# A change to a kernel

A Trainium2 kernel in raw Bass. Each change is traced through the code before it is run; then its result is given, and at the end why.

## The inputs

From the reference program:

~~~python
D_MODEL = 1024
BATCH = 1
SEQ = 512
DEPTH = 2
HEAD_DIM = 64
QBLOCK = 128
N_A = 8
N_B = 8
N_B_KV = 2
WINDOW = 128
N_C = 8
N_IDX = 8
D_IDX = 32
TOPK_MAX = 256
N_D = 8
Q_LORA = 256
KV_LORA = 128
QK_NOPE = 64
QK_ROPE = 32
V_DIM = 64
ROPE_THETA = 10000.0
REL_BUCKETS = 32
REL_MAX_EXACT = 16
REL_MAX_DIST = 128
REL_SLOTS = N_B + N_C
D_FF = 4 * D_MODEL
EPS = 1e-6
EVEN_SIZES = (N_A * HEAD_DIM, N_A * HEAD_DIM, N_A * HEAD_DIM, N_A,
              N_B * HEAD_DIM, N_B_KV * HEAD_DIM, N_B_KV * HEAD_DIM)
EVEN_IN = sum(EVEN_SIZES)
EVEN_OUT = N_A * HEAD_DIM + N_B * HEAD_DIM
ODD_SIZES = (N_C * HEAD_DIM, HEAD_DIM, HEAD_DIM,
             N_IDX * D_IDX, D_IDX, N_IDX,
             Q_LORA, KV_LORA, QK_ROPE)
ODD_IN = sum(ODD_SIZES)
ODD_OUT = N_C * HEAD_DIM + N_D * V_DIM
kernel_name = "hybrid_fox_swa_dsa_mla_trunk"
_drawn_inputs = setup_inputs
def setup_inputs(seed: int = 0) -> dict:
    key = jax.random.key(seed)
    ks = jax.random.split(key, 20)
    NE = (DEPTH + 1) // 2
    NO = DEPTH // 2
    f32 = jnp.float32
    def nrm(k, shape, fan_in):
        return jax.random.normal(k, shape, f32) * (fan_in ** -0.5)
    def gain(k, shape):
        return 1.0 + 0.02 * jax.random.normal(k, shape, f32)
    return {
        "x": jax.random.normal(ks[0], (BATCH, SEQ, D_MODEL), f32),
        "norm_mix_e": gain(ks[1], (NE, D_MODEL)),
        "w_in_e": nrm(ks[2], (NE, D_MODEL, EVEN_IN), D_MODEL),
        "b_forget": 2.0 + 0.5 * jax.random.normal(ks[3], (NE, N_A), f32),
        "sink_logits": 0.5 * jax.random.normal(ks[4], (NE, N_B), f32),
        "w_out_e": nrm(ks[5], (NE, EVEN_OUT, D_MODEL), EVEN_OUT),
        "norm_mix_o": gain(ks[6], (NO, D_MODEL)),
        "w_in_o": nrm(ks[7], (NO, D_MODEL, ODD_IN), D_MODEL),
        "norm_cq": gain(ks[8], (NO, Q_LORA)),
        "norm_ckv": gain(ks[9], (NO, KV_LORA)),
        "w_uq": nrm(ks[10], (NO, Q_LORA, N_D * (QK_NOPE + QK_ROPE)), Q_LORA),
        "w_ukv": nrm(ks[11], (NO, KV_LORA, N_D * (QK_NOPE + V_DIM)), KV_LORA),
        "w_out_o": nrm(ks[12], (NO, ODD_OUT, D_MODEL), ODD_OUT),
        "norm_mlp": gain(ks[13], (DEPTH, D_MODEL)),
        "w_mlp1": nrm(ks[14], (DEPTH, D_MODEL, D_FF), D_MODEL),
        "w_mlp2": nrm(ks[15], (DEPTH, D_FF, D_MODEL), D_FF),
        "rel_bias": 0.5 * jax.random.normal(ks[16], (REL_BUCKETS, REL_SLOTS), f32),
        "norm_final": gain(ks[17], (D_MODEL,)),
    }
def setup_inputs(seed=0):
    import zlib
    import numpy as np
    out = dict(_drawn_inputs(seed))
    spreads = {}
    factors = {'norm_mix_e': 4.436,
     'sink_logits': 8.0,
     'norm_mix_o': 5.97,
     'norm_cq': 8.0,
     'norm_ckv': 8.0,
     'norm_final': 2.868}
    for name, (base, spread) in spreads.items():
        noise = np.random.default_rng([zlib.crc32(name.encode()), seed]).standard_normal(out[name].shape)
        drawn = base * np.exp(spread * noise) if base else spread * noise
        out[name] = __import__('jax').numpy.asarray(drawn.astype(out[name].dtype))
    for name, factor in factors.items():
        out[name] = (out[name] * factor).astype(out[name].dtype)
    return out
~~~

## The kernel

This version passes the check below. Parts that the changes do not touch are left out, as marked.

~~~python
from contextlib import ExitStack
import numpy as np
import concourse.bass as bass
from concourse import mybir
F32 = mybir.dt.float32
F32R = mybir.dt.float32r
BF16 = mybir.dt.bfloat16
ALU = mybir.AluOpType
ACT = mybir.ActivationFunctionType
AX = mybir.AxisListType
P = 128
D = 1024
KT = D // P
S = 512
NQ = S // P
DFF = 4 * D
GROUPS = DFF // D
EPS = 1e-6
NEG = -1e30
TAKEN = -3e38
HD = 64
NH = 8
W = 128
# ... lines 24 to 30 stand in the diff
BUCKETS, MAX_EXACT, MAX_DIST = 32, 16, 128
EVEN_IN, ODD_IN = 2312, 1352
C_LEN, B_LEN = S + P - 1, 2 * W + P - 1
def shape_constants():
    def bucket(n):
        nf = np.float32(max(n, MAX_EXACT)) / np.float32(MAX_EXACT)
        large = MAX_EXACT + int(np.float32(np.log(nf)) / np.float32(np.log(MAX_DIST / MAX_EXACT))
                                * np.float32(BUCKETS - MAX_EXACT))
        return n if n < MAX_EXACT else min(large, BUCKETS - 1)
    onehot = np.zeros((BUCKETS + 1, 1024), np.float32)
    for i in range(C_LEN):
        dist = S - 1 - i
        onehot[bucket(dist) if dist >= 0 else BUCKETS, i] = 1
    for i in range(B_LEN):
        dist = 2 * W - 1 - i
        onehot[bucket(dist) if 0 <= dist < W else BUCKETS, C_LEN + i] = 1
    ident = np.eye(P, dtype=np.float32)
    hot = np.zeros((P, NH), np.float32)
    for q in range(4):
        hot[32 * q:32 * q + NH] = np.eye(NH)
    pos = np.arange(S, dtype=np.float32)
    inv = (np.float32(10000.0) ** (-np.arange(0, ROPE, 2, dtype=np.float32) / np.float32(ROPE))).astype(np.float32)
    ang = inv[:, None] * pos[None, :]
    cos, sin = np.cos(ang).astype(np.float32), np.sin(ang).astype(np.float32)
    rope = np.zeros((P, S), np.float32)
    rope[0:64] = 1
    rope[64:96] = np.concatenate([cos, cos])
    rope[96:128] = np.concatenate([-sin, sin])
    causal = np.where(np.arange(P)[None, :] <= np.arange(P)[:, None], 0, NEG).astype(np.float32)
    fixed = np.concatenate([ident, hot, ident[::-1], causal], axis=1)
    return {"c_onehot": onehot, "c_fixed": np.ascontiguousarray(fixed), "c_rope": rope}
N_CONST = 14
NORMS = ("mix_e", "mlp0", "mix_o", "cq", "ckv", "mlp1", "final")
NORM_TILES = (KT, KT, KT, 2, 1, KT, KT)
SQ_BEFORE = {k: sum(NORM_TILES[:i]) for i, k in enumerate(NORMS)}
ADD_BEFORE = {k: sum(NORM_TILES[:i]) - i for i, k in enumerate(NORMS)}
XG_BEFORE = {"mix_e": 0, "mlp0": KT, "mix_o": 2 * KT, "mlp1": 3 * KT, "final": 4 * KT}
def slab_plan():
# ... lines 69 to 71 left out
    odd = [("nar", 896), ("qi0", 640), ("qi1", 768), ("cq0", 936), ("cq1", 1064), ("ckv", 1192), ("kv", 512)] \
        + [(f"qc{i}", P * i) for i in range(4)]
    return even, odd
EVEN, ODD = slab_plan()
# ... lines 76 to 78 left out
N_IN1 = N_MLP0 + 2 * KT * GROUPS
N_OUT1 = N_IN1 + len(ODD)
N_MLP1 = N_OUT1 + KT
N_END = N_MLP1 + 2 * KT * GROUPS
NAR = N_IN1
GAIN = {"mix_e": 0, "mlp0": 8, "mix_o": 16, "mlp1": 24, "final": 32, "cq": 40, "ckv": 42}
N_GAIN = 43
def trunk(nc, x, norm_mix_e, w_in_e, b_forget, sink_logits, w_out_e, norm_mix_o, w_in_o, norm_cq, norm_ckv,
          w_uq, w_ukv, w_out_o, norm_mlp, w_mlp1, w_mlp2, rel_bias, norm_final,
          c_onehot, c_fixed, c_rope, out):
    with ExitStack() as ctx:
# ... lines 90 to 102 left out
        rstd_q = sb("rstd_q", [P, S])
# ... lines 104 to 113 left out
        rope = sb("rope", [P, S])
# ... lines 115 to 161 left out
        cq = (tiles(2), tiles(2))
        ckv = (take(S), take(S))
# ... lines 164 to 177 left out
        qc_raw = [rope[:, :], strip_raw[:, 0, :], strip_raw[:, 1, :], rstd[:, :]]
# ... lines 179 to 181 left out
        g_rows = rstd_q[0:N_GAIN, 0:P]
        table = rstd_q[0:BUCKETS + 1, P:P + 2 * NH]
        w_scaled = rstd_q[0:N_IDX, :]
# ... lines 185 to 198 left out
        slab_done = sem("slab_done")
        slab_taken = sem("slab_taken")
# ... lines 201 to 211 left out
        spread_done = sem("spread_done")
        norm_ready = sem("norm_ready")
# ... lines 214 to 277 left out
        def weights_of(n):
# ... lines 279 to 285 left out
            if N_IN1 <= n < N_OUT1:
                return block(w_in_o[0], ODD[n - N_IN1][1])
            return block(w_out_o[0], P * (n - N_OUT1))
# ... lines 289 to 328 left out
        def out_order(first):
            return list(range(KT)) if first == 0 else [4, 5, 6, 7, 0, 1, 2, 3]
        def head_steps(first, last):
            return range(first - (4 if attention(first) == "D" else 3), last)
        def latent(first, j):
            return first == 2 * NH <= j < 3 * NH
# ... lines 335 to 347 left out
        def _(sp):
# ... lines 349 to 396 left out
            for key, src in (("mix_e", norm_mix_e[0]), ("mlp0", norm_mlp[0]), ("mix_o", norm_mix_o[0]),
                             ("mlp1", norm_mlp[1]), ("final", norm_final), ("cq", norm_cq[0]), ("ckv", norm_ckv[0])):
# ... lines 399 to 405 left out
            sp.dma_start(rope[:, :], c_rope).then_inc(consts_loaded, 16)
# ... lines 407 to 425 left out
            for n in range(N_IN1, N_OUT1 + 4):
# ... lines 427 to 430 left out
            for n in range(N_OUT1 + 4, N_MLP1):
# ... lines 432 to 440 left out
        def _(pe):
# ... lines 442 to 459 left out
            def slab_tiles(n, ks, whole):
                pe.wait_ge(w_hi, n + 1)
                pe.wait_ge(w_lo, n + 1)
                for k in ks:
                    cols = slice(P * k, P * (k + 1))
                    last = product(pj(n)[:, :], (wh[:, n % 2, cols], wl[:, n % 2, cols]), (xh[:, k, :], xl[:, k, :]),
                                   start=k == whole[0], stop=k == whole[-1])
                if ks[-1] == whole[-1]:
                    last.then_inc(slab_done, 1)
            def sum_squares(norm):
                if norm == "ckv":
                    pe.wait_ge(norm_ready, NORMS.index(norm))
                    pe.wait_ge(sq_ready, SQ_BEFORE[norm] + 1)
                else:
                    pe.wait_ge(sq_added, ADD_BEFORE[norm] + NORM_TILES[NORMS.index(norm)] - 1)
                for a in range(NQ):
                    last = mm(bank[0][:, a:a + 1], sqsum[:, P * a:P * (a + 1)], ones[:, 0:1], start=True, stop=True)
                last.then_inc(sum_ready, 1)
            def spread(norm):
                pe.wait_ge(diag_ready, NORMS.index(norm) + 1)
                mm(bank[0][:, :], ones[:, :], sq[:, 0, :], start=True, stop=True).then_inc(spread_done, 1)
            def turn_values(n, b):
                pe.wait_ge(slab_taken, n + 1)
# ... lines 483 to 486 left out
            def mlp_group(n0, H0, norm, g):
                base = n0 + 16 * g
                for s in range(2 * KT):
                    n = base + s
                    pe.wait_ge(slab_taken, n - 3)
                    if s < KT:
                        wait = (lambda k: pe.wait_ge(xg_lo, XG_BEFORE[norm] + k + 1)) if s == 0 else None
                        part = {0: lambda: sum_squares(norm), 1: lambda: spread(norm)}.get(s) if isinstance(g, int) else None
# ... lines 495 to 564 left out
            def turn_probs(j):
                slot = j % 2
                if j == 0:
                    pe.wait_ge(slab_taken, N_OUT0)
                if j == 2 * NH:
                    pe.wait_ge(slab_taken, N_OUT1)
# ... lines 571 to 575 left out
                for i, (kt, b, col, q0, nq) in enumerate(parts):
                    if (i == 0 or parts[i - 1][1] != b):
                        before = [x for x in range(j) if x // (2 * NH) == j // (2 * NH) and any(bb == b for bb, _ in pt_banks(x))]
                        if before:
                            x = before[-1]
                            k = [bb for bb, _ in pt_banks(x)].index(b)
# ... lines 582 to 596 left out
            def values(j):
# ... lines 598 to 600 left out
                for i, (kt, b, col, q0, nq) in enumerate(pt_parts(j)):
                    k = [bb for bb, _ in pt_banks(j)].index(b)
# ... lines 603 to 613 left out
            def latent_query(h):
# ... lines 615 to 619 left out
                if h == 2:
                    pe.wait_ge(slab_taken, N_OUT1)
                for k in range(2):
                    last = product(latent_banks(h)[0][:, :],
                                   (wuq[0][:, k, P * h:P * (h + 1)], wuq[1][:, k, P * h:P * (h + 1)]),
                                   (cq[0][:, k, :], cq[1][:, k, :]), start=k == 0, stop=k == 1)
                last.then_inc(dq_ready, 1)
            def latent_key(h):
                if h == 0:
                    pe.wait_ge(norm_ready, NORMS.index("ckv") + 1)
                if h >= 2:
                    pe.wait_ge(dq_taken, 2 * h + 1)
                product(latent_banks(h)[1][0:64, :], (wuk[0][:, HD * h:HD * (h + 1)], wuk[1][:, HD * h:HD * (h + 1)]),
                        ckv).then_inc(dq_ready, 1)
            def heads(first, last, steps):
                for s in steps:
                    if first <= s + 2 < last:
                        scores(s + 2)
                    if latent(first, s + 4):
                        latent_query((s + 4) % NH)
                    if first <= s:
                        values(s)
                    if first <= s + 1 < last:
                        turn_probs(s + 1)
                    if latent(first, s + 4):
                        latent_key((s + 4) % NH)
            def out_projection(n0, first, last):
                order = out_order(first)
                pe.wait_ge(o_lo, last - 2)
                slab_tiles(n0, order[:-1], order)
# ... lines 650 to 652 left out
                if early:
                    slab_tiles(n0 + 1, order[:early], order)
                pe.wait_ge(o_lo, last)
                slab_tiles(n0, order[-1:], order)
                slab_tiles(n0 + 1, order[early:], order)
                for n in range(n0 + 2, n0 + KT):
                    if n >= n0 + 4:
                        pe.wait_ge(slab_taken, n - 3)
                    slab_tiles(n, order, order)
# ... lines 662 to 679 left out
            for n in range(N_OUT0):
# ... lines 681 to 683 left out
                if n >= 4:
                    pe.wait_ge(slab_taken, n - 3)
                if n == N_OUT0 - 1:
                    pe.wait_ge(p_lo, len(EVEN) - 4)
                    heads(0, 2 * NH, steps0[:2])
                width = NH if name == "fa" else P
                dst = pj(n)[0:NH, :] if name == "fa" else pj(n)[:, :]
                part = {0: lambda: sum_squares("mix_e"), 1: lambda: spread("mix_e")}.get(n)
                slab(n, n % 2, dst, (xh, xl), (lambda k: pe.wait_ge(xg_lo, k + 1)) if n == 0 else None, width,
                     part, KT - 1 if n == 0 else 3)
                prev = EVEN[n - 1][0] if n else ""
                if prev in ("va0", "va1", "va2", "va3", "vb"):
                    v = [e[0] for e in EVEN if e[0][0] == "v"].index(prev)
                    if v >= 2:
                        pe.wait_ge(p_lo, n - 2)
                    turn_values(n - 1, 1 + v % 2)
            heads(0, 2 * NH, steps0[2:-1])
            out_projection(N_OUT0, 0, 16)
            mlp(N_MLP0, 0, "mlp0")
            def input_slab(i, norm_part=None, after=KT - 1):
                n = N_IN1 + i
                pe.wait_ge(slab_taken, n - 3)
                slab(n, n % 2, pj(n)[:, :], (xh, xl), (lambda k: pe.wait_ge(xg_lo, 2 * KT + k + 1)) if i == 0 else None,
                     norm_part=norm_part, after=after)
            input_slab(0, lambda: sum_squares("mix_o"), 4)
            input_slab(1, lambda: spread("mix_o"), 3)
            input_slab(2)
            input_slab(3)
            pe.wait_ge(wi_scaled, 1)
            for a in range(NQ):
                last = nc.tensor.transpose(bank[3][:, 8 * a:8 * a + 8], w_scaled[:, P * a:P * (a + 1)],
                                           ident[0:8, 0:8])
            last.then_inc(wi_turned, 1)
            pe.wait_ge(p_lo, len(EVEN) + 3)
            for i in range(N_IDX):
                r = 32 * (i % 4)
                for blk in (1, 2, 3):
                    if i:
                        pe.wait_ge(relu_ready, 3 * (i - 1) + blk)
                    w = SC[blk][1]
# ... lines 724 to 729 stand in the diff
                    pe.wait_ge(low_lo, KT)
                if a >= 2:
# ... lines 732 to 742 stand in the diff
            latent_values(0)
            latent_values(1)
            input_slab(9, lambda: heads(2 * NH, 4 * NH, steps1[:1]), 3)
            latent_values(2)
            latent_values(3)
            input_slab(10, lambda: heads(2 * NH, 4 * NH, steps1[1:2]), 3)
            heads(2 * NH, 4 * NH, steps1[2:-1])
            out_projection(N_OUT1, 16, 32)
            mlp(N_MLP1, KT * GROUPS, "mlp1")
            pe.wait_ge(slab_taken, N_END)
            sum_squares("final")
            pe.wait_ge(xg_hi, XG_BEFORE["final"] + KT)
            for a in range(NQ):
                for half in range(2):
                    i = 2 * a + half
                    if i >= 6:
                        pe.wait_ge((fin_v, fin_a)[half], (i - 6) // 2 + 1)
                    for k in range(4):
                        last = nc.tensor.transpose(bank[1 + i % 6][:, P * k:P * (k + 1)],
                                                   xT[:, 4 * half + k, P * a:P * (a + 1)], ident[:, :])
                    last.then_inc(fin_turned, 1)
        @block.scalar
        def _(act):
            def copy(dst, src, scale=1.0):
                return nc.scalar.activation(dst, src, ACT.Copy, scale=scale)
            def split(slot, loaded, free, width=P):
                act.wait_ge(raw_loaded[slot], loaded)
                if free is not None:
                    act.wait_ge(slab_done, free)
                copy(wh[:, slot, 0:KT * width], raw[:, slot, 0:KT * width]).then_inc(w_hi, 1)
            def split_slab(n):
                if n < N_END:
                    split(n % 2, raw_count(n), n - 1 if n >= 2 else None, NH if n == 0 else P)
            def square(norm, m, src, wait=None):
                if wait is not None:
                    act.wait_ge(*wait)
                if m == 0:
                    if NORMS.index(norm):
                        act.wait_ge(sum_ready, NORMS.index(norm))
# ... lines 782 to 787 left out
            def root(norm):
                act.wait_ge(rec_ready, NORMS.index(norm) + 1)
# ... lines 790 to 792 left out
            def projected(p, name, n):
                t = tbuf[:, n % 2, :]
                if name[0] == "v":
                    v = [e[0] for e in EVEN if e[0][0] == "v"].index(name)
# ... lines 797 to 808 left out
                act.wait_ge(slab_taken, n + 1)
# ... lines 810 to 829 left out
                elif name[0:2] == "cq" or name == "ckv":
                    norm = name[0:2] if name[0:2] == "cq" else name
                    m = int(name[2]) if norm == "cq" else 0
                    square(norm, m, t)
                    g = GAIN[norm] + m
                    copy(cq[0][:, m, :] if norm == "cq" else ckv[0], t, gain[:, g:g + 1]).then_inc(p_hi, 1)
# ... lines 836 to 840 left out
            def forget_gate(p):
# ... lines 842 to 847 left out
                copy(fl[0:NH, :], rstd_q[0:NH, :]).then_inc(p_hi, 1)
# ... lines 849 to 851 left out
            def mlp_group(n0, H0, g, norm=None, low=False):
                for s in range(2 * KT):
# ... lines 854 to 859 left out
                    elif norm:
                        m = s - KT
                        square(norm, m, xT[:, m, :], (slab_taken, n + 1))
# ... lines 863 to 892 left out
            def heads(first, last, steps):
                for s in steps:
                    if first <= s + 3 < last and attention(s + 3) in "BC":
                        strip(s + 3)
                    if latent(first, s + 1):
                        factors_of_sums(s + 1)
                    if first <= s:
# ... lines 900 to 904 left out
                    if latent(first, s + 3):
# ... lines 906 to 908 left out
                    if first == 2 * NH and 0 <= s - first < 4:
                        i = s - first
                        act.wait_ge(slab_taken, N_OUT1 - 3 + i)
                        copy(qc[0][:, i, :], qc_raw[i]).then_inc(qc_hi, 1)
                    if first <= s + 2 < last:
# ... lines 914 to 925 left out
                    if first <= s:
# ... lines 927 to 929 left out
                    if latent(first, s + 4):
# ... lines 931 to 933 left out
            def out_projection(n0, norm):
                for m in range(KT):
                    n = n0 + m
                    act.wait_ge(slab_done, n + 1)
                    split_slab(n + 2)
                    square(norm, m, xT[:, m, :], (slab_taken, n + 1))
# ... lines 940 to 962 left out
            split_slab(0)
            split_slab(1)
            act.wait_ge(x_copied, 2 * NQ)
            act.wait_ge(setup_act, 1)
            for m in range(KT):
                normed_hi("mix_e", m)
                square("mix_e", m, xT[:, m, :])
            root("mix_e")
            steps = head_steps(0, 2 * NH)
            for n in range(N_OUT0):
                if n == N_OUT0 - 1:
                    heads(0, 2 * NH, steps[:2])
                split_slab(n + 2)
                if 0 < n <= len(EVEN) - 4:
                    projected(n - 1, EVEN[n - 1][0], n - 1)
            heads(0, 2 * NH, steps[2:3])
            for n in range(N_OUT0 - 4, N_OUT0):
                projected(n, EVEN[n][0], n)
            heads(0, 2 * NH, steps[3:])
            out_projection(N_OUT0, "mlp0")
            mlp(N_MLP0, 0, "mlp0", "mix_o", low=True)
            p0 = len(EVEN)
            root("mix_o")
            split_slab(N_IN1 + 2)
            split_slab(N_IN1 + 3)
            projected(p0, "nar", N_IN1)
            projected(p0 + 1, "qi0", N_IN1 + 1)
            split_slab(N_IN1 + 4)
            projected(p0 + 2, "qi1", N_IN1 + 2)
            split_slab(N_IN1 + 5)
            projected(p0 + 3, "cq0", N_IN1 + 3)
            for i in range(N_IDX):
                for blk in (1, 2, 3):
                    c0, w = SC[blk]
                    act.wait_ge(idx_ready, 3 * i + blk)
                    if i:
                        act.wait_ge(idx_added, 3 * (i - 1) + blk)
                    else:
# ... lines 1001 to 1006 stand in the diff
            last.then_inc(kr_hi, 1)
            def latent_values_hi(a):
                act.wait_ge(diag_ready, NORMS.index("ckv") + 1)
# ... lines 1010 to 1019 stand in the diff
                if i == 8:
                    root("ckv")
                    projected(p0 + 6, "kv", N_IN1 + 6)
                if i == 9:
                    latent_values_hi(0)
                    latent_values_hi(1)
                    heads(2 * NH, 4 * NH, steps[:1])
                if i == 10:
                    latent_values_hi(2)
                    latent_values_hi(3)
                    heads(2 * NH, 4 * NH, steps[1:2])
                split_slab(n + 2)
            heads(2 * NH, 4 * NH, steps[2:])
            out_projection(N_OUT1, "mlp1")
            mlp(N_MLP1, KT * GROUPS, "mlp1", "final")
            root("final")
            act.wait_ge(fin_ready, 1)
            for a in range(NQ):
                act.wait_ge(fin_turned, 2 * a + 2)
                if a >= 2:
                    act.wait_ge(out_stored[a % 2], 16)
                copy(otok[:, a % 2, 512:1024], bank[1 + (2 * a + 1) % 6][:, :], fin[:, 3, a:a + 1]).then_inc(fin_a, 1)
        @block.gpsimd
        def _(pool):
            def sub(dst, a, b):
                return nc.gpsimd.tensor_tensor(dst, a, b, ALU.subtract)
            def split(slot, n, width=P):
                pool.wait_ge(w_hi, n + 1)
                c = slice(0, KT * width)
                sub(wl[:, slot, c], raw[:, slot, c], wh[:, slot, c].bitcast(F32)).then_inc(w_lo, 1)
            def mlp(n0, groups):
                with pool.Fori(0, groups) as g:
                    for s in range(2 * KT):
                        split((n0 + s) % 2, 16 * g + (n0 + s))
            def low(m):
                src, dst = low_pieces()[m]
                pool.wait_ge(low_hi, m + 1)
# ... lines 1057 to 1074 left out
                    sub(strip_l[:, slot, 0:width], strip_raw[:, slot, 0:width],
                        strip_h[:, slot, 0:width].bitcast(F32)).then_inc(prep_ready, 1)
            def heads(first, last, steps):
                for s in steps:
                    if first == 2 * NH and 0 <= s - first < 4:
                        i = s - first
                        pool.wait_ge(qc_hi, i + 1)
                        sub(qc[1][:, i, :], qc_raw[i], qc[0][:, i, :].bitcast(F32)).then_inc(qc_lo, 1)
                    if first <= s + 3 < last and s + 3 >= 2:
                        prepare(s + 3)
                    if latent(first, s + 3):
                        split_key(s + 3)
                    if latent(first, s + 4):
                        rotate_query(s + 4)
                        split_query(s + 4)
            def rotate_query(j):
                h = j % NH
                if h:
                    pool.wait_ge(dq_lo, 2 * h)
                else:
                    pool.wait_ge(w_lo, N_OUT1)
                pool.wait_ge(dq_taken, 2 * h + 1)
                nc.gpsimd.tensor_tensor(tbuf[64:96, 0, :], tbuf[64:96, 0, :], sq[64:96, 0, :], ALU.add).then_inc(dq_t, 1)
            def split_query(j):
                h, slot = j % NH, j % 2
                pool.wait_ge(dq_hi, 2 * h + 1)
                pool.wait_ge(dq_t, h + 1)
                sub(qd[1][0:96, slot, :], tbuf[0:96, 0, :], qd[0][0:96, slot, :].bitcast(F32)).then_inc(dq_lo, 1)
            def split_key(j):
                h, slot = j % NH, j % 2
                pool.wait_ge(dq_hi, 2 * h + 2)
                sub(kd[1][0:HD, slot, :], tbuf[0:HD, 1, :], kd[0][0:HD, slot, :].bitcast(F32)).then_inc(dq_lo, 1)
            for n in range(N_OUT0 + 2):
                if n in (N_OUT0 - 4, N_OUT0 - 3):
                    prepare(n - (N_OUT0 - 4))
                split(n % 2, n, NH if n == 0 else P)
            heads(0, 2 * NH, head_steps(0, 2 * NH))
# ... lines 1112 to 1118 stand in the diff
                    low(m)
            pool.wait_ge(idx_added, 3 * N_IDX)
            for blk in (1, 2, 3):
                c0 = SC[blk][0] + P * blk
                last = nc.gpsimd.affine_select(out=score[:, c0:c0 + P], in_=score[:, c0:c0 + P], compare_op=ALU.is_ge,
# ... lines 1124 to 1130 stand in the diff
                if n == N_OUT1:
                    heads(2 * NH, 4 * NH, steps[1:2])
            heads(2 * NH, 4 * NH, steps[2:])
            for n in range(N_OUT1 + 2, N_MLP1):
                split(n % 2, n)
            mlp(N_MLP1, GROUPS)
        @block.vector
        def _(dve):
            v = nc.vector
            own = Steps(dve, step_v)
            def f(ap):
                return ap.bitcast(F32)
            def sub(dst, a, b):
                return v.tensor_tensor(dst, a, f(b), ALU.subtract)
            def token_factors(norm, sums):
                width = {"cq": Q_LORA, "ckv": KV_LORA}.get(norm, D)
                ms, b, y = fin[:, 0, :], fin[:, 1, :], fin[:, 2, :]
                i = NORMS.index(norm) + 1
                dve.wait_ge(sum_ready, i)
                own.link(v.tensor_scalar(ms, sums, 1.0 / width, EPS, ALU.mult, ALU.add))
                v.reciprocal(b, ms).then_inc(rec_ready, 1)
                dve.wait_ge(root_ready, i)
                own.link(v.scalar_tensor_tensor(b, y, -0.5, y, ALU.mult, ALU.mult))
                own.link(v.tensor_tensor(b, b, ms, ALU.mult))
                own.link(v.scalar_tensor_tensor(fin[:, 3, :], b, 1.5, y, ALU.add, ALU.mult))
            def spread_factors(norm):
                token_factors(norm, bank[0][:, 0:NQ])
                for a in range(NQ):
                    last = v.tensor_scalar(sq[:, 0, P * a:P * (a + 1)], ident, fin[:, 3, a:a + 1], None, ALU.mult)
                last.then_inc(diag_ready, 1)
            def take_factors(norm, dst, factor=None):
                dve.wait_ge(spread_done, NORMS.index(norm) + 1)
                if factor is None:
                    last = v.tensor_copy(dst, bank[0][:, :])
                else:
                    last = v.tensor_tensor(dst, bank[0][:, :], factor, ALU.mult)
                last.then_inc(norm_ready, 1)
                dve.wait_ge(norm_ready, NORMS.index(norm) + 1)
            def rsqrt(norm, dst):
                spread_factors(norm)
                take_factors(norm, dst)
            def take_slab(n, scale=1.0, dst=None):
                dve.wait_ge(slab_done, n + 1)
                rank = n if n < N_OUT0 else len(EVEN) + n - N_IN1
                if rank >= 3 and dst is None:
                    dve.wait_ge(p_lo, rank - 1)
                v.scalar_tensor_tensor(tbuf[:, n % 2, :] if dst is None else dst, pj(n)[:, :], scale, rstd[:, :], ALU.mult, ALU.mult)\
                    .then_inc(slab_taken, 1)
# ... lines 1179 to 1189 left out
            def projected(p, name, n):
                t = tbuf[:, n % 2, :]
                dve.wait_ge(p_hi, p + 1)
                if name == "fa":
                    own.link(sub(fl[32:32 + NH, :], rstd_q[0:NH, :], fl[0:NH, :]))
# ... lines 1195 to 1222 left out
                elif name[0:2] == "cq" or name == "ckv":
                    norm = "cq" if name[0:2] == "cq" else "ckv"
                    m = int(name[2]) if norm == "cq" else 0
                    hi, lo = (cq[0][:, m, :], cq[1][:, m, :]) if norm == "cq" else ckv
                    g = GAIN[norm] + m
                    if m:
                        add_squares("cq", 1)
# ... lines 1230 to 1236 left out
            def forget_gate():
                t0, t1, s0, s1, q0 = tbuf[0:NH, 0, :], tbuf[0:NH, 1, :], sq[0:NH, 0, :], sq[0:NH, 1, :], rstd_q[0:NH, :]
                dve.wait_ge(slab_done, 1)
                own.link(v.tensor_tensor(t0, pj(0)[0:NH, :], rstd[0:NH, :], ALU.mult))
                v.tensor_scalar(t0, t0, bfor[:, :], None, ALU.add).then_inc(slab_taken, 1)
                dve.wait_ge(slab_taken, 1)
# ... lines 1243 to 1255 left out
            def mlp_group(n0, H0, g, norm=None):
                for s in range(2 * KT):
# ... lines 1258 to 1260 left out
                    if s < KT:
                        H = 8 * g + (H0 + s)
                        t, h = tbuf[:, s % 2, :], sq[:, s % 2, :]
                        v.tensor_tensor(t, ps, rstd[:, :], ALU.mult).then_inc(slab_taken, 1)
                        dve.wait_ge(slab_taken, n + 1)
# ... lines 1266 to 1270 left out
                    else:
                        m = s - KT
                        v.tensor_tensor(xT[:, m, :], ps, xT[:, m, :], ALU.add).then_inc(slab_taken, 1)
# ... lines 1274 to 1283 left out
            def out_projection(n0, norm):
                for m in range(KT):
                    dve.wait_ge(slab_done, n0 + m + 1)
                    v.tensor_tensor(xT[:, m, :], pj(n0 + m)[:, :], xT[:, m, :], ALU.add).then_inc(slab_taken, 1)
                    if m:
                        add_squares(norm, m)
                    normed_lo(norm, m)
            def maxima(j):
                if j >= 2:
                    dve.wait_ge(exp_done, 3 * (j - 1))
                us = units(j)
                for i, (blk, b, col, w, _) in enumerate(us):
                    dve.wait_ge(scores_ready, 3 * j + b + 1)
                    m = v.reduce_max(negmax[:, j % 2, blk:blk + 1], bank[b][:, col:col + w], AX.X, negate=True)
                    if i + 1 == len(us) or us[i + 1][1] != b:
                        m.then_inc(max_ready, 1)
            def sums(j):
                dve.wait_ge(exp_done, 3 * (j + 1))
                if j >= 2:
                    if attention(j - 2) == "D":
                        dve.wait_ge(diag_made, 4 * ((j - 2) % NH + 1))
                    else:
                        dve.wait_ge(probs_ready, normed_before(j - 1))
                v.reciprocal(rsum[:, j % 2, :], expsum[:, j % 2, :]).then_inc(rsum_ready, 1)
            def normalise(j):
                sums(j)
                dve.wait_ge(rsum_ready, j + 1)
                for blk, _, _, w, pc in units(j):
                    pr = probs[:, j % 2, pc:pc + w]
                    v.tensor_scalar(pr, pr, rsum[:, j % 2, blk:blk + 1], None, ALU.mult).then_inc(probs_ready, 1)
            def outputs_lo(j):
                tile, r = out_tile(j)
                dve.wait_ge(o_hi, j + 1)
                sub(xl[r:r + HD, tile, :], out_bank(j)[r:r + HD, :], xh[r:r + HD, tile, :]).then_inc(o_lo, 1)
            def heads(first, last, steps):
                for s in steps:
                    if first <= s:
                        for k, (b, w) in enumerate(pt_banks(s)):
                            dve.wait_ge(pt_hi, pt_before(s) + k + 1)
                            c = slice(PT_COL[b], PT_COL[b] + w)
                            sub(probT_l[:, c], bank[b][:, 0:w], probT_h[:, c]).then_inc(pt_lo, 1)
                    if first <= s + 2 < last:
                        maxima(s + 2)
                    if first <= s + 1 < last and attention(s + 1) != "D":
# ... lines 1328 to 1337 stand in the diff
                        take_latent_key(s + 4)
                    if first == 2 * NH and s + 2 - first == ROUNDS - EARLY_ROUNDS:
                        v.tensor_scalar(mask_c[:, :], score[:, :], 0.5 * TAKEN, NEG, ALU.is_gt, ALU.mult)\
                            .then_inc(mask_ready, 1)
            def take_latent_query(j):
                h = j % NH
                scale = float((HD + ROPE) ** -0.5)
                if h:
                    dve.wait_ge(dq_lo, 2 * h - 1)
                dve.wait_ge(dq_ready, 2 * h + 1)
                v.scalar_tensor_tensor(tbuf[0:96, 0, :], latent_banks(h)[0][0:96, :], scale, rstd_q[0:96, :], ALU.mult, ALU.mult)
                v.scalar_tensor_tensor(sq[64:96, 0, :], latent_banks(h)[0][96:128, :], scale, rstd_q[96:128, :],
                                       ALU.mult, ALU.mult).then_inc(dq_taken, 1)
            def take_latent_key(j):
                h = j % NH
                if h:
                    dve.wait_ge(dq_lo, 2 * h)
                dve.wait_ge(dq_ready, 2 * h + 2)
                v.tensor_tensor(tbuf[0:HD, 1, :], latent_banks(h)[1][0:HD, :], rstd_k[0:HD, :], ALU.mult).then_inc(dq_taken, 1)
            def top8():
                for blk in (1, 2, 3):
                    c0, w = SC[blk]
                    last = v.max(best8[:, blk - 1, :], score[:, c0:c0 + w])
                own.link(last)
                for blk in (1, 2, 3):
                    c0, w = SC[blk]
                    last = v.match_replace(score[:, c0:c0 + w], best8[:, blk - 1, :], score[:, c0:c0 + w], TAKEN)
                own.link(last)
            def rotate(t, dst):
                a, b = sq[64:96, 0, :], sq[64:96, 1, :]
                v.tensor_tensor(a, t[64:96, :], rope[64:96, :], ALU.mult)
                own.link(v.tensor_tensor(b, t[96:128, :], rope[96:128, :], ALU.mult))
                return v.tensor_tensor(dst, a, b, ALU.add)
            v.memset(sinks[:, :, :], NEG)
            v.memset(table[BUCKETS:BUCKETS + 1, :], NEG)
            v.memset(ones[:, :], 1.0)
            v.memset(fl[0:64, :].bitcast(F32), 0.0)
            v.memset(fl[64:128, :].bitcast(F32), 1.0)
# ... lines 1376 to 1385 left out
            for n in range(1, len(EVEN) - 4):
                take_slab(n, HD ** -0.5 if EVEN[n][0][0] == "q" else 1.0)
                projected(n - 1, EVEN[n - 1][0], n - 1)
            projected(len(EVEN) - 5, "vb", len(EVEN) - 5)
            steps = head_steps(0, 2 * NH)
            dve.wait_ge(spread_done, 1)
            dve.wait_ge(bias_stored, 16)
            for i in range(4):
                if i == 3:
                    heads(0, 2 * NH, steps[:2])
                take_slab(N_OUT0 - 4 + i, HD ** -0.5, qb_raw[i])
            heads(0, 2 * NH, steps[2:3])
            for n in range(N_OUT0 - 4, N_OUT0):
                projected(n, EVEN[n][0], n)
            heads(0, 2 * NH, steps[3:])
            out_projection(N_OUT0, "mlp0")
            mlp(N_MLP0, 0, "mlp0", "mix_o")
            p0 = len(EVEN)
            rsqrt("mix_o", rstd[:, :])
            take_slab(N_IN1)
            dve.wait_ge(slab_taken, N_IN1 + 1)
            rotate(tbuf[:, N_IN1 % 2, :], kr32).then_inc(kr_rotated, 1)
            for i in (1, 2):
                take_slab(N_IN1 + i)
                projected(p0 + i - 1, ODD[i - 1][0], N_IN1 + i - 1)
            take_slab(N_IN1 + 3)
            projected(p0 + 2, "qi1", N_IN1 + 2)
            dve.wait_ge(wi_turned, 1)
            v.tensor_copy(widx[:, :, :].rearrange("p a b -> p (a b)"), bank[3][:, 0:NQ * N_IDX]).then_inc(widx_ready, 1)
            dve.wait_ge(widx_ready, 1)
            dve.wait_ge(low_lo, KT)
            projected(p0 + 3, "cq0", N_IN1 + 3)
            for i in range(N_IDX):
                for blk in (1, 2, 3):
                    c0, w = SC[blk]
                    dve.wait_ge(relu_ready, 3 * i + blk)
                    wcol = widx[:, blk, i:i + 1]
                    if i == 0:
                        e = v.tensor_scalar(score[:, c0:c0 + w], relu[:, c0:c0 + w], wcol, None, ALU.mult)
                    else:
                        dve.wait_ge(idx_added, 3 * (i - 1) + blk)
# ... lines 1427 to 1432 stand in the diff
            last.then_inc(kr_ready, 1)
            dve.wait_ge(causal_cut, 1)
            def latent_values_lo(a):
                dve.wait_ge(dv_hi, a + 1)
# ... lines 1437 to 1443 stand in the diff
                if i < 7:
# ... lines 1445 to 1458 stand in the diff
                    take_factors("ckv", rstd_k[:, :])
                    latent_values_lo(0)
                    latent_values_lo(1)
                if i == 9:
                    latent_values_lo(2)
                    latent_values_lo(3)
                for _ in range(ROUNDS_AT[i]):
                    top8()
            heads(2 * NH, 4 * NH, steps[2:])
            out_projection(N_OUT1, "mlp1")
            mlp(N_MLP1, KT * GROUPS, "mlp1", "final")
            token_factors("final", bank[0][:, 0:NQ])
            v.tensor_copy(fin[:, 0, :], fin[:, 3, :]).then_inc(fin_ready, 1)
            for a in range(NQ):
                dve.wait_ge(fin_turned, 2 * a + 1)
                if a >= 2:
                    dve.wait_ge(out_stored[a % 2], 16)
                v.tensor_scalar(otok[:, a % 2, 0:512], bank[1 + (2 * a) % 6][:, :], fin[:, 3, a:a + 1], None, ALU.mult)\
                    .then_inc(fin_v, 1)
_INS = ["x", "norm_mix_e", "w_in_e", "b_forget", "sink_logits", "w_out_e", "norm_mix_o", "w_in_o", "norm_cq",
        "norm_ckv", "w_uq", "w_ukv", "w_out_o", "norm_mlp", "w_mlp1", "w_mlp2", "rel_bias", "norm_final"]
def kernel(**inputs):
    import concourse.bacc as bacc
    from concourse.bass_utils import run_bass_kernel_spmd
    nc = bacc.Bacc("TRN2", target_bir_lowering=False, num_devices=1)
    given = {name: np.ascontiguousarray(inputs[name]) for name in _INS}
    given.update(shape_constants())
    arrays, args = {}, []
    for name, a in given.items():
        arrays[f"in_{name}"] = a
        args.append(nc.dram_tensor(f"in_{name}", a.shape, mybir.dt.from_np(a.dtype), kind="ExternalInput").ap())
    out = nc.dram_tensor("out", (1, S, D), F32, kind="ExternalOutput").ap()
    trunk(nc, *args, out)
    result = run_bass_kernel_spmd(nc, [arrays], core_ids=[0])
    return result.results[0]["out"]
~~~

## The check

Each version is built for the chip and then run in the instruction-level simulator with its race detector on. The run must end, and the outputs must be finite and agree with the reference within bounds. A version can fail by a data race, a semaphore race, a deadlock, NaN or inf, wrong values, a read of memory that it has not written, or a refusal by the build. The simulator fills memory that was never written with NaN and refuses most reads of bytes that still belong to an earlier tile.

## Change 1, to the kernel above

~~~diff
--- before.py
+++ after.py
@@ -24,7 +24,7 @@
 N_IDX, D_IDX = 8, 32
 TOPK = min(256, S // 4)
 ROUNDS = TOPK // 8
-ROUNDS_AT = (0, 0, 0, 0, 1, 1, 2, 0, 1, 2, 2)
+ROUNDS_AT = (0, 0, 0, 0, 0, 1, 2, 1, 1, 2, 2)
 EARLY_ROUNDS = sum(ROUNDS_AT)
 ROPE = 32
 Q_LORA, KV_LORA = 256, 128
@@ -724,6 +724,10 @@
                     qs = slice(P * blk, P * (blk + 1))
                     product(bank[blk - 1][:, 0:w], (qi[0][r:r + 32, i // 4, qs], qi[1][r:r + 32, i // 4, qs]),
                             (ki[0][r:r + 32, 0:w], ki[1][r:r + 32, 0:w])).then_inc(idx_ready, 1)
+                n = N_IN1 + 4 + i // 4
+                if i % 4 == 0:
+                    pe.wait_ge(slab_taken, n - 3)
+                slab_tiles(n, [2 * (i % 4), 2 * (i % 4) + 1], range(KT))
             def latent_values(a):
                 if a == 0:
                     pe.wait_ge(p_lo, len(EVEN) + 6)
@@ -732,11 +736,11 @@
                     pe.wait_ge(dv_lo, a - 1)
                 ts = slice(P * a, P * (a + 1))
                 product(bank[1 + a % 2][:, :], (ckv[0][:, ts], ckv[1][:, ts]), wuv).then_inc(dv_ready, 1)
-            input_slab(4)
             pe.wait_ge(relu_ready, 3 * N_IDX)
-            input_slab(5, lambda: sum_squares("cq"))
-            input_slab(6, lambda: spread("cq"))
-            input_slab(7, lambda: sum_squares("ckv"), 5)
+            input_slab(6, lambda: sum_squares("cq"), 2)
+            input_slab(7, lambda: spread("cq"), 2)
+            pe.wait_ge(norm_ready, NORMS.index("cq") + 1)
+            sum_squares("ckv")
             pe.wait_ge(widx_ready, 1)
             turn_values(N_IN1 + 6, 3)
             input_slab(8, lambda: spread("ckv"))
@@ -1001,6 +1005,9 @@
                         act.wait_ge(low_lo, KT)
                     nc.scalar.activation(relu[:, c0:c0 + w], bank[blk - 1][:, 0:w], ACT.Relu,
                                          scale=float(D_IDX ** -0.5)).then_inc(relu_ready, 1)
+                if i == 5:
+                    split_slab(N_IN1 + 6)
+                    projected(p0 + 4, "cq1", N_IN1 + 4)
             act.wait_ge(kr_rotated, 1)
             for slot in range(2):
                 last = copy(kr[0][:, slot, :], kr32)
@@ -1010,10 +1017,8 @@
                 act.wait_ge(dv_ready, a + 1)
                 copy(vd[0][:, a, :], bank[1 + a % 2][:, :], fin[:, 3, a:a + 1]).then_inc(dv_hi, 1)
             steps = head_steps(2 * NH, 4 * NH)
-            for i in range(4, len(ODD)):
+            for i in range(5, len(ODD)):
                 n = N_IN1 + i
-                if i == 5:
-                    projected(p0 + 4, "cq1", n - 1)
                 if i == 6:
                     projected(p0 + 5, "ckv", n - 1)
                     root("cq")
@@ -1112,7 +1117,7 @@
             for n in range(N_OUT0 + 2, N_MLP0):
                 split(n % 2, n)
             mlp(N_MLP0, GROUPS - 1)
-            for n in range(N_IN1 - 2 * KT, N_IN1 + 6):
+            for n in range(N_IN1 - 2 * KT, N_IN1 + 7):
                 split(n % 2, n)
                 m = n - (N_IN1 - KT) - 2
                 if 0 <= m < KT:
@@ -1124,7 +1129,7 @@
                                                fill=NEG, base=0, pattern=[[-1, P]], channel_multiplier=1)
             last.then_inc(causal_cut, 1)
             steps = head_steps(2 * NH, 4 * NH)
-            for n in range(N_IN1 + 6, N_OUT1 + 2):
+            for n in range(N_IN1 + 7, N_OUT1 + 2):
                 split(n % 2, n)
                 if n == N_OUT1 - 1:
                     heads(2 * NH, 4 * NH, steps[:1])
@@ -1328,10 +1333,10 @@
                         normalise(s + 1)
                     if latent(first, s + 4):
                         take_latent_query(s + 4)
+                    if latent(first, s + 2):
+                        sums(s + 2)
                     if first == 2 * NH and 0 <= s + 2 - first < ROUNDS - EARLY_ROUNDS:
                         top8()
-                    if latent(first, s + 2):
-                        sums(s + 2)
                     if first <= s:
                         outputs_lo(s)
                     if latent(first, s + 4):
@@ -1427,6 +1432,10 @@
                         e = v.scalar_tensor_tensor(score[:, c0:c0 + w], relu[:, c0:c0 + w], wcol, score[:, c0:c0 + w],
                                                    ALU.mult, ALU.add)
                     e.then_inc(idx_added, 1)
+                if i == 4:
+                    take_slab(N_IN1 + 4)
+                if i == 5:
+                    projected(p0 + 4, "cq1", N_IN1 + 4)
             dve.wait_ge(kr_hi, 1)
             for slot in range(2):
                 last = sub(kr[1][:, slot, :], kr32, kr[0][:, slot, :])
@@ -1437,7 +1446,7 @@
                 v.scalar_tensor_tensor(vd[1][:, a, :], bank[1 + a % 2][:, :], fin[:, 3, a:a + 1], f(vd[0][:, a, :]),
                                        ALU.mult, ALU.subtract).then_inc(dv_lo, 1)
             steps = head_steps(2 * NH, 4 * NH)
-            for i in range(4, len(ODD)):
+            for i in range(5, len(ODD)):
                 n = N_IN1 + i
                 if i >= 9:
                     heads(2 * NH, 4 * NH, steps[i - 9:i - 8])
@@ -1445,14 +1454,11 @@
                     take_slab(n)
                 else:
                     take_slab(n, HD ** -0.5, qc_raw[i - 7])
-                if i == 4:
-                    projected(p0 + 4, "cq1", n)
                 if i == 5:
                     projected(p0 + 5, "ckv", n)
                     spread_factors("cq")
-                if i == 6:
+                if i == 7:
                     take_factors("cq", rstd_q[:, :], rope[:, :])
-                if i == 7:
                     spread_factors("ckv")
                     projected(p0 + 6, "kv", n - 1)
                 if i == 8:
~~~

### Trace

1. The hunks in diff order.
 - `ROUNDS_AT` changes entries 4 and 7.
 - PE indexer loop: slab tiles of N_IN1+4 and +5 are added between `idx_ready` products (`pj` banks, `slab_taken`, `slab_done`, `wh`/`wl`).
 - PE afterwards: `input_slab(4)` and `(5)` are removed, the cq sum moves to slab 6 and the cq spread to slab 7; the ckv sum follows slab 7 behind a new `norm_ready` wait (bank 0).
 - ACT: `split_slab(N_IN1 + 6)` and `projected(cq1)` move into the indexer at i == 5.
 - ACT: the later loop starts at 5.
 - Pool: slab +6 is split before the causal cut; the second loop starts at +7.
 - DVE heads: `sums` and `top8` swap.
 - DVE indexer: `take_slab(+4)` at i == 4 and `projected(cq1)` at i == 5.
 - DVE later loop: starts at 5, and `take_factors("cq", rstd_q[:, :], rope[:, :])` moves from i == 6 to i == 7.

2. Rounds. Old sum: 1+1+2+0+1+2+2 = 9. New sum: 0+1+2+1+1+2+2 = 9. `TOPK` is 128 and `ROUNDS` is 16, so 7 rounds stay in the heads in both versions. Entry 4 is never visited by the new loop, and it is 0, so no round is lost.

3. PE indexer. At i = 0 to 3 the pairs k = 0,1 / 2,3 / 4,5 / 6,7 build slab +4; at i = 4 to 7 they build slab +5. `start` falls on k = 0 and `stop` on k = 7; `last.then_inc(slab_done, 1)` fires at i = 3 and i = 7, once each. Before i = 0, `pe.wait_ge(slab_taken, n - 3)` asks for N_IN1+1, and at i = 4 for N_IN1+2, both raised before DVE's indexer loop. Could the split accumulation be cleared by the index products? Those write banks 0, 1 and 2. The `pj` mapping is left out, so its bank cannot be printed here. The bits are cleared per bank by a first matmul (the Trainium skill, PSUM page), so different banks do not interfere; the printed lines show no sharing.

4. Weights for those slabs. ACT splits +4 and +5 before its indexer loop; split +5 needs `slab_done` N_IN1+4, which slabs 0 to 3 supply. Split +6 at ACT i == 5 needs `slab_done` N_IN1+5, raised by PE at i = 3. Pool's `split(+6)` waits for `w_hi` N_IN1+7, raised there; its `low` jobs end at n = N_IN1+1, ahead of it. Nothing PE needs for i = 0 to 7 sits behind that Pool wait, because split +5 precedes it. No cycle.

5. The cq1 chain. DVE i == 4 waits for `slab_done` N_IN1+5 (PE i = 3) and `p_lo` len(EVEN)+3, then raises `slab_taken` to N_IN1+5. ACT i == 5 waits for exactly N_IN1+5 in `projected`, squares, and raises `p_hi`. DVE i == 5 waits for that `p_hi`. ACT's relu of i = 5 needs `idx_added` only of i = 4, which DVE issues before its take. The loop runs forward on all three engines.

6. The norm chain on PE. `input_slab(6)` runs `sum_squares("cq")`, with `sq_added` from cq1. ACT `projected("ckv")` waits for `sum_ready` 4, met inside slab 6. DVE i = 5: take slab +5, `projected("ckv")`, `spread_factors("cq")`, which raises `diag_ready` to 4 after ACT's `root("cq")`. Slab 7 then runs `spread("cq")`, raising `spread_done` to 4, and goes on to its remaining tiles and `slab_done` N_IN1+8. PE then waits for `norm_ready` 4, supplied by DVE `take_factors("cq")` at i = 7, whose preceding `take_slab(+7)` needs only slab 7 to be done. No deadlock. Bank 0 is read by `take_factors` before the new wait lets `sum_squares("ckv")` overwrite it.

7. ACT's later loop. Its i = 5 splits +7 (`slab_done` N_IN1+6, from PE i = 7); i = 6 splits +8; i = 7 splits +9. Slab +6 is split once, in the indexer. Pool covers up to +6 in one range and +7 onwards in the next, with no gap or duplicate.

8. DVE at i = 7, in issue order. ODD[7] is `qc0`, since `nar, qi0, qi1, cq0, cq1, ckv, kv` fill 0 to 6. The first statement is `take_slab(n, HD ** -0.5, qc_raw[i - 7])`, and `qc_raw = [rope[:, :], ...]`, so its destination is all of `rope`, [128, 512]. Next comes `take_factors("cq", rstd_q[:, :], rope[:, :])`, whose instruction is `v.tensor_tensor(dst, bank[0][:, :], factor, ALU.mult)` with `factor` = `rope`. Does the read still meet the sine and cosine table? Formerly it ran at i = 6, one trip before the overwrite, and its `norm_ready` wait closed the read before the write. Now the write is first, and no reload of `rope` appears among the printed DVE lines.

9. Is that write at least ordered with the read? `take_slab` raises `slab_taken` to N_IN1+8, and DVE does not wait on it. With `dst` given, the `p_lo` wait is skipped too. The only wait between is `dve.wait_ge(spread_done, 4)`. PE raises that in the middle of slab 7, before slab 7's last tile, hence before DVE's write could start; it says nothing of the write's completion. The Trainium skill (Vector engine page) states that the per-op DRAIN does not make a same-engine read-after-write safe without a semaphore. The surrounding code acts on that: `rotate` uses `own.link`, `normalise` waits for `rsum_ready`, and the MLP waits for `slab_taken` n+1 before reading `t`. Here such a wait is absent, so two accesses to 2 KiB per partition of `rope` are unordered.

10. Consequence for values. Even if the write lands first, `rstd_q` becomes the cq factor times scaled qc0 projections instead of 1, cos and sin; `take_latent_query` then multiplies every D-head query by it. The data would be finite and wrong.

11. Heads swap. `sums` touches `rsum`, and `top8` touches `score` and `best8`. The mask follows both, so the order between them carries no data. This closes.

12. Forecast. The semaphore chains appear to move forward, so the run should reach DVE i = 7. There the write to `rope` by `take_slab` and the read by `take_factors` have no ordering wait, on every schedule. The race detector should meet that before outputs are compared; wrong values rank second.

Verdict before the run: it fails with a data race (chance of passing: 3 in 100).

### Result

The version failed with a data race.

~~~text
RaceCondition: Single-core race (core 0)
READ(rope) without proper synchronization with prior op WRITE(rope) which is DVE instruction #549, but this READ is only synchronized with DVE instructions through #548.
Prior Instruction I-8980 : DVE TensorScalarPtr wait:S[slab_done]>=99 out=[dt.float32@rope_set:[[512, 128], [1, 512]]] in=[dt.float32@bank6_set:[[512, 128], [1, 512]], 0.125, dt.float32@rstd_set:[[512, 128], [1, 512]]] op0=AluOpType.mult reverse0=False op1=AluOpType.mult reverse1=False apply_transpose=False is_tensor_scalar_addr=False is_scalar_tensor_tensor=True is_tensor_tensor_scan=False negate_second_output=False  update:S[slab_taken]++1
Current Instruction I-8982 : DVE TensorTensor wait:S[spread_done]>=4 out=[dt.float32@rstd_q_set:[[512, 128], [1, 512]]] in=[dt.float32@bank0_set:[[512, 128], [1, 512]], dt.float32@rope_set:[[512, 128], [1, 512]]] op=AluOpType.mult  update:S[norm_ready]++1
~~~

## Trying a fix

Steps 8 and 9 found this fault. I-8980 is their `take_slab` of `qc0`, writing `rope` as DVE instruction #549; I-8982 is the `take_factors` read, covered only through #548, since `spread_done>=4` orders nothing on DVE. The read must come first, as a bare wait would keep wrong factors.

~~~diff
--- before.py
+++ after.py
@@ -1451,4 +1451,6 @@
                 if i >= 9:
                     heads(2 * NH, 4 * NH, steps[i - 9:i - 8])
+                if i == 7:
+                    take_factors("cq", rstd_q[:, :], rope[:, :])
                 if i < 7:
                     take_slab(n)
@@ -1459,5 +1461,4 @@
                     spread_factors("cq")
                 if i == 7:
-                    take_factors("cq", rstd_q[:, :], rope[:, :])
                     spread_factors("ckv")
                     projected(p0 + 6, "kv", n - 1)
~~~

The table is now read before `qc0` overwrites it, and the `norm_ready` wait inside `take_factors` closes that read. The earlier wait for `spread_done` 4 adds no cycle: slab 7 asks only for `slab_taken` N_IN1+4, long since raised, and for `diag_ready` 4 from DVE at i == 5. The ckv sum still follows `norm_ready` 4. What remains is a hidden fault in the moved indexer work, whose buffers partly rest on left-out lines. Chance of passing: 83 in 100.

The patched version passed the check.

The pass confirms the order: `take_factors` reads `rope` and its `norm_ready` wait ends the read before `take_slab` writes. This cures the fault (the patched version was not run on a chip). It gives up taking slab 7 ahead of the factors; the rest of the change stays, its hunks not tested singly.

The forecast's "slab 7 asks only for" is false: its tiles also need their weights, for which the `slab` helper that `input_slab` calls (left out above) waits with `w_hi` and `w_lo`, n + 1, here N_IN1+8.

The words that `spread_done>=4` "orders nothing on DVE" are too broad. PE raises it after `diag_ready` 4, so it follows the DVE instruction of i == 5 that raises `diag_ready`; it does not follow the later take of slab 7.

## Why change 1 failed

The rule, from the message and the Vector engine page of the Trainium skill, is that program order on one engine does not make a read after a write safe. Before the change, the `norm_ready` wait completed the read on trip 6, ahead of trip 7's write.

For a copy of the tail of a tile just written, that page's measurement found the writer's last columns (about 32 in bf16) stale, so a chip would likely multiply mostly by the newly written projections and give wrong D-head queries (not run).

The trace in hindsight. The forecast was right, and steps 8 and 9 decided it. Step 3 places the `slab_taken` wait before i = 0, but in the diff it stands inside that trip, after its three index products; this changes nothing in the outcome.

Step 3 rested on the left-out `pj` mapping, and step 9's placing of the spread inside slab 7 on the left-out `slab` helper. The first run reached I-8982, and the patched version ran to its end, which settles the deadlock doubts of steps 4 to 6 for the order that it keeps.

Step 10's wrong values are the second effect of the same ordering. The patched version does not have them, because its read comes first.

To carry over. When a read is moved later, check whether any instruction that it now follows writes the same tile, directly or through an alias such as `qc_raw`, and which wait finishes the read before the overwrite.
